# A change to a kernel

A Trainium2 kernel in raw Bass. Each change is traced through the code before it is run; then its result is given, and at the end why.

## The inputs

From the reference program:

~~~python
D_MODEL = 1024
BATCH = 1
SEQ = 256
DEPTH = 2
N_MEM = 256
HEAD_DIM = 64
ROPE_THETA = 500000.0
ROPE_FRACTION = 4
RMS_EPS = 1e-6
NEG_INF = -1e30
TINY = 1e-20
DSA_HEADS = 8
DSA_IDX_HEADS = 8
DSA_IDX_DIM = 32
DSA_TOPK = 256
DSA_QBLOCK = 128
MOBA_HEADS = 8
MOBA_BLOCK = 256
MOBA_TOPK = 3
MOBA_QBLOCK = 32
NSA_HEADS = 16
NSA_GROUPS = 4
NSA_CMP_LEN = 32
NSA_CMP_STRIDE = 16
NSA_SEL_LEN = 64
NSA_SEL_TOPK = 16
NSA_WINDOW = 512
NSA_QBLOCK = 32
NSA_FORCE = 1e4
MEM_HEADS = 4
MEM_HEAD_DIM = 128
D_FF = ((8 * D_MODEL + 3 * 256 - 1) // (3 * 256)) * 256
AB_SIZES = (DSA_HEADS * HEAD_DIM, HEAD_DIM, HEAD_DIM, DSA_IDX_HEADS * DSA_IDX_DIM, DSA_IDX_DIM, DSA_IDX_HEADS, MOBA_HEADS * HEAD_DIM, MOBA_HEADS * HEAD_DIM, MOBA_HEADS * HEAD_DIM)
AB_WIDTH = sum(AB_SIZES)
AB_MIX_WIDTH = (DSA_HEADS + MOBA_HEADS) * HEAD_DIM
C_SIZES = (NSA_HEADS * HEAD_DIM,) + (NSA_GROUPS * HEAD_DIM,) * 6 + (NSA_HEADS * 3,)
C_WIDTH = sum(C_SIZES)
C_MIX_WIDTH = NSA_HEADS * HEAD_DIM
def setup_inputs(seed=0):
    out = dict(first_inputs(seed))
    for name, value in second_inputs(seed + 1).items():
        if name != "x":
            out[name + "_2"] = value
    return out
def setup_inputs(seed=0):
    import zlib
    import numpy as np
    out = dict(_drawn_inputs(seed))
    spreads = {}
    factors = {'norm_mem': 8.0,
     'norm_mem_src': 7.384,
     'dsa_q_norm': 8.0,
     'dsa_k_norm': 8.0,
     'moba_q_norm': 8.0,
     'moba_k_norm': 8.0,
     'nsa_q_norm': 8.0,
     'nsa_kcmp_norm': 8.0,
     'nsa_ksel_norm': 8.0,
     'nsa_kwin_norm': 8.0,
     'nsa_cmp_pos_k': 7.731,
     'mem_q_norm': 8.0,
     'mem_k_norm': 8.0,
     'gm_ln_b_2': 20.39,
     'mla_q_norm_g_2': 8.0,
     'mla_kv_norm_g_2': 4.918,
     'hg_norm_g_2': 23.431,
     'ffn_norm_g_2': 3.654,
     'gm_ln_g_2': 8.0,
     'gm_b_s_2': 2.682,
     'ff_conv_b_2': 8.0}
    for name, (base, spread) in spreads.items():
        noise = np.random.default_rng([zlib.crc32(name.encode()), seed]).standard_normal(out[name].shape)
        drawn = base * np.exp(spread * noise) if base else spread * noise
        out[name] = jnp.asarray(drawn.astype(out[name].dtype))
    for name, factor in factors.items():
        out[name] = (out[name] * factor).astype(out[name].dtype)
    return out
~~~

## The kernel

This version passes the check below. Parts that the changes do not touch are left out, as marked.

~~~python
from contextlib import ExitStack
import numpy as np
import concourse.bass as bass
from concourse import mybir
F32 = mybir.dt.float32
I32 = mybir.dt.int32
ALU = mybir.AluOpType
ACT = mybir.ActivationFunctionType
AX_X = mybir.AxisListType.X
P = 128
TOK = 256
TT = TOK // P
D = 1024
DK = D // P
HD = 64
# ... lines 16 to 24 left out
MEM_HEADS, MEM_DIM = 4, 128
# ... lines 26 to 37 left out
HALVES = (slice(0, P), slice(P, TOK))
class Linear:
    def __init__(self, name, kind, K, N, freer):
        self.name, self.kind, self.K, self.N, self.freer = name, kind, K, N, freer
def ffn_tail(tag):
    return [Linear("up" + tag, "S", DK, 2 * FT, "dve"), Linear("down" + tag, "S", FT, DK, "dve")]
def make_plan():
# ... lines 45 to 65 left out
        else:
            plan += [Linear("hg_f", "S", DK, 8, "act"), Linear("hg_q", "S", DK, 8, "dve"),
                     Linear("hg_v", "T", DK, 8, "dve"),
                     Linear("hg_g", "F", DK, 8, "act"), Linear("hg_o", "F", DK, DK, "dve")]
        plan += [Linear(f"cup{i}", "S", DK, 2 * FT, "dve"), Linear(f"cdown{i}", "S", FT, DK, "dve")]
    tile = group = pairs = 0
    freed = {"dve": 0, "act": 0}
    who, used, counts = [], [], [0, 0]
    for lin in plan:
# ... lines 75 to 80 stand in the diff
            places += [PANEL] * len(lin.panels)
            engines += ["dve"] * len(lin.panels)
        if lin.kind == "S":
            grows = lin.grows = lin.K < lin.N or lin.name.startswith("hg")
            if lin.name.startswith("hg"):
                lin.units = [("half", (0, 1))] if lin.name == "hg_f" else []
                lin.units += [("pair", (n, n + 1)) for n in range(2 * len(lin.units), lin.N, 2)]
            elif lin.name.startswith("gm_u"):
                lin.units = [("pair", (n, n + 1)) if n in GM_PAIRED else ("one", (n + e,))
                             for n in range(0, lin.N, 2) for e in range(1 if n in GM_PAIRED else 2)]
# ... lines 91 to 96 left out
            else:
                lin.units = [("pair", (n, n + 1)) for n in range(0, lin.N - TAIL, 2)]
                lin.units.append(("tail", tuple(range(lin.N - TAIL, lin.N))))
# ... lines 100 to 105 left out
            for kind, ns in lin.units:
                for n in ns:
                    lin.at[n] = group + len(places)
                    if kind != "pair":
                        places.append([(group + len(places)) % 2])
# ... lines 111 to 119 left out
        lin.groups = len(places)
        for engine, place in zip(engines, places):
# ... lines 122 to 126 left out
    last, waits = {}, []
    for g, place in enumerate(used):
        need = {}
        for bank in place:
# ... lines 131 to 144 left out
PLAN, FREER, TILES, USED, BANK_WAITS = make_plan()
# ... lines 146 to 175 left out
NORM_NSA = (NSA_HEADS + 2 * NSA_GROUPS) * HD
# ... lines 177 to 187 left out
HID, TM, QT = 0, 5632, 11008
QRT, KT, KWT, OT, PB, PT, MEMS = QT + 2048, QT + 4096, QT + 6144, QT + 7168, QT + 9216, QT + 10752, QT + 11776
ARENA = MEMS + 2 * DK * TOK
def build(nc, stream, adaw_d, crow_d, xin, memin, cols_d, rows_d, gmrows_d, gmws_d, cmpw_d, consts_d, pos_d, out_d):
    with ExitStack() as ctx:
# ... lines 193 to 208 left out
        stat = sb("stat", [P, 7, 56])
        att_s = sb("att_s", [P, 3, 3, 2])
        pair01 = ctx.enter_context(nc.psum_tensor("pair01", [P, 2, 512], F32))
# ... lines 212 to 214 left out
        banks = [pair01[:, 0, :], pair01[:, 1, :], *singles, pair56[:, 0, :], pair56[:, 1, :], bank7]
# ... lines 216 to 221 left out
        def sem(name):
            if name not in sems:
                sems[name] = ctx.enter_context(nc.semaphore(name))
            return sems[name]
# ... lines 226 to 243 left out
        tm = view(TM, TT, 2688)
# ... lines 245 to 249 left out
        memT, mT = view(MEMS, DK, TOK), view(MEMS + DK * TOK, DK, TOK)
# ... lines 251 to 294 left out
        def add_units(tag, pairs, make):
            first = len(units)
# ... lines 297 to 351 left out
        U_MEM0 = add_units("mem0", 2, mem_unit)
        U_NSA = [add_units("nsa", 8, nsa_units(kind)) for kind in range(3)]
        U_MEM1 = add_units("mem1", 2, mem_unit)
# ... lines 355 to 423 left out
        for lin in PLAN.values():
# ... lines 425 to 446 left out
        def _(pool):
# ... lines 448 to 486 left out
            pool.wait_ge(sem("freed_dve"), FREER[PLAN["hg_q"].g0 + PLAN["hg_q"].groups - 1][1])
# ... lines 488 to 493 left out
        def _(pe):
            seen, released = [0], [0]
            def mm(out, lhsT, rhs, start, stop):
                return nc.tensor.matmul(out, lhsT, rhs, start=start, stop=stop)
            def tile(t, n=1):
                d = t // SLAB
                while seen[0] <= d:
                    pe.wait_ge(sem(f"slab_in{seen[0] % RING}"), 16 * (seen[0] // RING + 1))
                    seen[0] += 1
                at = t % (RING * SLAB) * P
                return ring[:, at:at + n * P]
            def release(ins, free, t):
                n = t // SLAB - released[0]
                if n > 0 and free:
                    ins.then_inc(sem("slab_used"), n)
                    released[0] += n
            def bank_free(g):
                for engine, n in BANK_WAITS[g].items():
                    if engine == "dve" and n in HALF_FREED:
                        pe.wait_ge(sem("x_half"), HALF_FREED[n])
                    else:
                        pe.wait_ge(sem("freed_" + engine), n)
            def linear(name, moving, ready=None, after=None, norm=None, head=0):
# ... lines 517 to 519 left out
                def whole(n):
# ... lines 521 to 527 left out
                    last.then_inc(sem("mm_done"), 1)
                def half(n, first, i):
# ... lines 530 to 540 left out
                    if i == 1:
                        last.then_inc(sem("mm_done"), 1)
# ... lines 543 to 555 left out
                elif lin.kind == "T":
                    for p in range(0, lin.N, 4):
                        w = min(4, lin.N - p)
                        for tt in range(TT):
# ... lines 560 to 566 left out
                            last.then_inc(sem("mm_done"), 1)
# ... lines 568 to 571 left out
            def panels(name, ready):
                lin = PLAN[name]
                t, g = lin.tile0, lin.g0
                for tt in range(TT):
# ... lines 576 to 581 left out
                    last.then_inc(sem("mm_done"), 1)
                for u, (t, g) in enumerate(lin.panels):
# ... lines 584 to 601 left out
                    product(5, 1, lambda j: h[:, 2 * j + 1, HALVES[0]], given(0, 1)).then_inc(sem("panel_first"), 1)
                    if u == 0:
                        pe.wait_ge(sem("moving_summed"), MOVING_SUMS[name] + 1)
                    else:
                        pe.wait_ge(sem("freed_dve"), FREER[g - 1][1])
# ... lines 607 to 611 left out
                    product(3, 0, lambda j: h[:, 2 * j + 1, HALVES[1]], summed(3)).then_inc(sem("mm_done"), 1)
            def seven(name, moving, sums, ready, sums_done, norm=None, after=None):
# ... lines 614 to 626 left out
                def whole(t, g):
# ... lines 628 to 631 left out
                    last.then_inc(sem("mm_done"), 1)
                def pair(p, t, g):
# ... lines 634 to 672 left out
                    ins.then_inc(sem("mm_done"), 1)
                p = 0
                for kind, ns in lin.units:
# ... lines 676 to 682 left out
                    else:
                        for i in range(TT):
                            for at in range(len(ns)):
# ... lines 686 to 688 left out
                                elif kind == "tail":
                                    bank = banks[LATE[at]]
                                    if at == 0:
                                        pe.wait_ge(sem("freed_dve"), FREER[g - 1][1])
                                        before = lambda: norm_sum(norm, 0)
                                last = half(at, i, t + at * lin.K, bank, kind == "half", before)
                                if i == 1:
                                    last.then_inc(sem("mm_done"), 1)
# ... lines 697 to 708 left out
            def norm_sum(name, i):
# ... lines 710 to 715 left out
                mm(out, ones, h[:, DK - 1, HALVES[i]], False, True).then_inc(sem("sum_done"), 1)
# ... lines 717 to 732 left out
            def turns(name, ready=None, value=1):
                first, jobs = turn_sets[name]
# ... lines 735 to 742 left out
            def memory_products(i):
                emitted = [0]
                def more():
# ... lines 746 to 748 left out
                    tt, k = divmod(n % (2 * DK), DK)
                    g, w = lin.g0 + tt, lin.N
                    if n == 0:
                        pe.wait_ge(sem("mT_done"), i + 1)
                    if k == 0:
                        bank_free(g)
                    last = mm(banks[SPARE][:, 0:w * P], mT[:, k, tt * P:tt * P + P], tile(lin.tile0 + k * w, w),
                              k == 0, k == DK - 1)
                    release(last, tt == 0 and k == 0, lin.tile0)
                    if k == DK - 1:
                        last.then_inc(sem("mm_done"), 1)
                return more
            def latent_products(n):
# ... lines 762 to 764 left out
                t, g = lin.tile0, lin.g0 + max(n - 2, 0)
                bank_free(g)
                if n < 2:
                    for m in range(lin.N):
                        for k in range(lin.K):
                            last = mm(banks[SPARE][:, m * TOK:m * TOK + TOK], tile(t + m * lin.K + k),
                                      (ckvT if n else cqT[:, k, :]), k == 0, k == lin.K - 1)
                else:
                    last = mm(banks[SPARE][:, :], ckvT[:, HALVES[n - 2]], tile(t, 4), True, True)
                last.then_inc(sem("mm_done"), 1)
            def latent_read(u):
                if u == U_MLA[0] + 3 * TT:
                    pe.wait_ge(sem("freed_act"), FREER[PLAN["mla_knc"].g0][1])
# ... lines 778 to 785 stand in the diff
                        operands(u)
                    if u >= 2:
                        pe.wait_ge(sem("scores_read"), u - 1)
                    for e in range(2):
                        parts = un["s"][e]
                        for i, (q, k) in enumerate(parts):
                            ins = mm(spair[u % 2][:, e, 0:un["nk"]], q, k, i == 0, i == len(parts) - 1)
                    ins.then_inc(sem("scores_done"), 1)
                def turn_p(u):
# ... lines 795 to 797 left out
                    if u > behind:
                        pe.wait_ge(sem("pT_copied"), u - behind)
                    tb = banks[TB[u % 2 * behind]]
                    if nk < P:
                        for e in range(2):
                            ins = mm(tb[0:nk, e * TOK:e * TOK + P], pb[:, u % 3, e, 0:nk], ident, True, True)
# ... lines 804 to 809 left out
                def values(u):
                    un = units[u]
                    kp = min(un["nk"], P)
                    if u == U_MLA[0] + 2 * TT:
                        pe.wait_ge(sem("freed_act"), FREER[PLAN["mla_vb"].g0 + TT - 1][1])
                    pe.wait_ge(sem("pT_copied"), u + 1)
                    if u >= 2:
                        pe.wait_ge(sem("o_read"), u - 1)
                    ob = banks[OB[u % 2]]
                    for e in range(2):
                        vs = un["v"][e]
                        out = ob[HD * e:HD * e + HD, 0:P] if un["dv"] == HD else ob[:, e * P:e * P + P]
                        for kt, v in enumerate(vs):
                            ins = mm(out, v, pT[0:kp, u % 2, 2 * e + kt, :], kt == 0, kt == len(vs) - 1)
                    ins.then_inc(sem("o_done"), 1)
                scores(first)
                for i in range(first, last_unit + 3):
                    if i + 1 < last_unit:
                        scores(i + 1)
                    if between is not None:
                        between(i - first)
                    if behind and first <= i - 2 < last_unit:
                        turn_p(i - 2)
                    if i - 3 >= first:
                        values(i - 3)
                    if not behind and first <= i - 2 < last_unit:
                        turn_p(i - 2)
            def down(name, norm):
                def ready(at, k, half):
                    if name in ("down0", "down1"):
                        if k:
                            pe.wait_ge(sem("hid_up"), (FT - 1) * int(name[-1]) + k)
                        else:
                            pe.wait_ge(sem("freed_dve"), FREER[PLAN["up" + name[-1]].g0 + 1][1])
                    else:
                        pe.wait_ge(sem("hid_done"), FT * int(name[-1]) + k + 1)
                seven(name, lambda k: hid[:, k, :], downT, ready, MOVING_SUMS[name] + len(PLAN[name].ktiles), norm)
            def ffn(i, norm):
                ready = h_ready(f"ffn{i}")
                seven(f"up{i}", lambda k: h[:, k, :], upT[i],
                      lambda at, k, half: at is not None and ready(at, k, half),
                      MOVING_SUMS[f"up{i}"] + 1)
# ... lines 852 to 863 stand in the diff
                pe.wait_ge(sem("ones_set"), 1)
                for n, k in enumerate((0, 1, 4, 5)):
                    pe.wait_ge(sem("first_added"), n // 2 + 1)
                    last = mm(banks[SUMB][:, 0:TOK], ones, h[:, k, :], n == 0, n == 3)
                last.then_inc(sem("sum_done"), 1)
                pe.wait_ge(sem("const_in"), 16)
                def idx_batch(b):
                    if b >= 1:
                        pe.wait_ge(sem("idx_relu"), 2 * b)
                    for i in range(2):
                        for a in range(2):
                            r = 32 * (2 * (b % 2) + a)
                            last = mm(banks[SB[a]][:, i * TOK:i * TOK + TOK], qrT[r:r + 32, i, b // 2 * P:b // 2 * P + P],
# ... lines 877 to 879 left out
                def ab_between(group):
                    if group == 1:
                        for k in range(DK):
                            norm_part("mem", k)
                    if group == 2:
                        turns("idx", "idx_rope")
                    if group == 3:
                        pe.wait_ge(sem("turn_copied"), turn_sets["idx"][0] + 2)
                    if 3 <= group < 7:
                        idx_batch(group - 3)
                    if group in (5, 7, 9):
                        turns(f"ab{group // 2 - 2}", "ab_rope", group // 2 - 1)
                linear("ab_in", lambda k: h[:, k, :], first_ready, ab_between)
# ... lines 893 to 895 left out
                pe.wait_ge(sem("freed_dve"), FREER[lin.g0 + lin.groups - 1][1])
# ... lines 897 to 946 left out
                pe.wait_ge(sem("freed_dve"), FREER[lin.g0 + lin.groups - 1][1])
# ... lines 948 to 955 left out
                for i in range(LAYERS2):
# ... lines 957 to 979 left out
                    elif i % 3 == 1:
# ... lines 981 to 996 left out
                        pe.wait_ge(sem("freed_dve"), FREER[g][1])
                        pe.wait_ge(sem("freed_act"), FREER[PLAN["mla_knb"].g0 + 1][1])
# ... lines 999 to 1099 left out
        def _(act):
            seq = [0]
            def link(ins):
                seq[0] += 1
                ins.then_inc(sem("act_chain"), 1)
                act.wait_ge(sem("act_chain"), seq[0])
# ... lines 1106 to 1111 left out
            def whole_squares(name, src, dst):
# ... lines 1113 to 1116 left out
                for k in range(DK):
                    if name == "mix0" and k == DK // 2:
                        act.wait_ge(sem("x_in2"), 16)
                    nc.scalar.activation(dst[:, k, :], src[:, k, :], ACT.Square).then_inc(sem("sq_done"), 1)
                root(name, slice(0, TOK), 0)
            def first_copy(g, e):
                act.wait_ge(sem("mm_done"), g + 1)
                nc.scalar.copy(e[:, 7, :], banks[USED[g][0]][:, 0:P]).then_inc(sem("first_copied"), 1)
            def squares(name, shift=None, ebuf=None):
                lin = PLAN[SOURCE[name]]
                late = lin.g0 + lin.groups - DK
                for k in range(DK - TAIL):
# ... lines 1129 to 1131 left out
                    act.wait_ge(sem("freed_dve"), FREER[g][1])
                    nc.scalar.activation(h[:, k, :], x[:, k, :], ACT.Square).then_inc(sem("sq_done"), 1)
                for i in range(TT):
                    for n in range(TAIL):
# ... lines 1136 to 1138 left out
                        else:
                            act.wait_ge(sem("freed_dve"), FREER[late + k][1])
# ... lines 1141 to 1147 left out
            def turn_copies(name):
                first, jobs = turn_sets[name]
# ... lines 1150 to 1154 left out
            def memory_out(i, n):
                lin = PLAN[f"memk{i}" if n < 2 else f"memva{i}"]
                g, c, w = lin.g0 + n % 2, 512 * (n // 2), lin.N * P
                act.wait_ge(sem("mm_done"), g + 1)
                nc.scalar.copy(tm[:, n % 2, c:c + w], banks[SPARE][:, 0:w]).then_inc(sem("freed_act"), 1)
            def attention(first, last_unit, between=None):
                def probs(u):
                    un = units[u]
                    act.wait_ge(sem("max_done"), u + 1)
                    for e in range(2):
                        p = pb[:, u % 3, e, 0:un["nk"]]
                        ins = nc.scalar.activation(p, p, ACT.Exp, bias=att_s[:, u % 3, 0, e:e + 1],
                                                   accum_out=att_s[:, u % 3, 1, e:e + 1])
                    ins.then_inc(sem("exp_done"), 1)
                def copy_p(u):
                    un = units[u]
                    nk = un["nk"]
                    act.wait_ge(sem("pT_done"), u + 1)
                    if u >= 2:
                        act.wait_ge(sem("o_done"), u - 1)
                    tb = banks[TB[0 if between is not None else u % 2]]
                    if nk == TOK:
                        ins = nc.scalar.copy(pT[:, u % 2, :, :].rearrange("p a q -> p (a q)"), tb[:, :])
                    else:
                        kp = min(nk, P)
                        ins = nc.scalar.copy(pT[0:kp, u % 2, 0:4:2, :],
                                             tb[0:kp, :].rearrange("p (a q) -> p a q", a=4)[:, 0:4:2, :])
                    ins.then_inc(sem("pT_copied"), 1)
                for i in range(first, last_unit + 2):
                    if i < last_unit:
                        probs(i)
                    if i - 2 >= first:
                        copy_p(i - 2)
                    if between is not None:
                        between(i - first)
            def roots(before, value, src, n, scale, after):
                act.wait_ge(sem(before), value)
                nc.scalar.activation(src, src, ACT.Sqrt, bias=EPS_COL[0:n], scale=scale).then_inc(sem(after), 1)
            def gates(name, ebuf):
                lin = PLAN[name]
                act.wait_ge(sem("mm_done"), lin.g0 + 1)
                nc.scalar.activation(hid[:, 0, :], banks[USED[lin.g0][0]][:, 0:TOK], ACT.Silu
                                     ).then_inc(sem("freed_act"), 1)
                for t in range(1, FT):
                    first_copy(lin.g0 + 1 + t, ebuf[:, t % 2])
                    act.wait_ge(sem("freed_dve"), FREER[lin.g0 + 1 + t][1])
                    nc.scalar.activation(hid[:, t, :], ebuf[:, t % 2, 0:2, :].rearrange("p a q -> p (a q)"), ACT.Silu
                                         ).then_inc(sem("gated"), 1)
            def conv(i):
# ... lines 1204 to 1206 left out
                def first_tap(t, w):
# ... lines 1208 to 1210 left out
                    if t in paired:
                        act.wait_ge(sem("freed_dve"), FREER[paired[t]][1])
                        e = list(paired).index(t) % 2
                        source = high[:, e, 2 * w:2 * w + 2, :].rearrange("p a q -> p (a q)")
                    else:
                        act.wait_ge(sem("mm_done"), lin.at[n] + 1)
                        source = banks[USED[lin.at[n]][0]][:, 0:TOK]
# ... lines 1218 to 1220 left out
                def gate(t):
                    if t in paired:
                        act.wait_ge(sem("pair_tapped"), 2 * (tapped + list(paired).index(t)) + 1)
                    else:
                        act.wait_ge(sem("freed_dve"), FREER[lin.at[t]][1])
# ... lines 1226 to 1228 left out
                        first_copy(paired[t], high[:, list(paired).index(t) % 2])
                    if t >= 1:
                        gate(t - 1)
                    if t < FT:
                        first_tap(t, 0)
                        first_tap(t, 1)
            EPS_COL = stat[:, 0, 0:1]
            def memory_keys(i):
# ... lines 1237 to 1243 stand in the diff
            def body():
                act.wait_ge(sem("eps_done"), 1)
                nc.scalar.activation(stat[:, 0, 1:2], EPS_COL, ACT.Square)
                whole_squares("mix0", x, h)
                whole_squares("mem", memT, mT)
                act.wait_ge(sem("cols_in"), 16)
                act.wait_ge(sem("crow_in"), 16)
                nc.scalar.activation(crow[:, :], crow[:, :], ACT.Silu).then_inc(sem("c_done"), 1)
# ... lines 1252 to 1263 left out
                def ab_roots(i):
                    roots("ab_sums", i + 1, stat[:, 1, 0:TT * AB_PARTS[i][1]], P, 1.0 / HD, "ab_root")
# ... lines 1266 to 1309 left out
                for i in range(LAYERS2):
                    if i % 3 == 0:
# ... lines 1312 to 1314 left out
                        for t in range(TT):
                            act.wait_ge(sem("mm_done"), lin.g0 + t + 1)
                            nc.scalar.activation(gm_v[:, t, 0:512], banks[USED[lin.g0 + t][0]][:, :], gelu,
                                                 accum_out=stat[:, 3, 4 * t:4 * t + 1]).then_inc(sem("freed_act"), 1)
                        for u, (_, g) in enumerate(lin.panels):
                            act.wait_ge(sem("panel_first"), len(lin.panels) * n3 + u + 1)
                            nc.scalar.copy(wide[:, 7, :], banks[5][:, 0:TOK]).then_inc(sem("first_copied"), 1)
                            act.wait_ge(sem("freed_dve"), FREER[g][1])
                            for t in range(TT):
                                at = 4 * t + u + 1
                                nc.scalar.activation(
                                    gm_v[:, t, 512 * (u + 1):512 * (u + 2)].rearrange("p (a q) -> p a q", a=2),
                                    wide[:, t:4:2, :], gelu, accum_out=stat[:, 3, at:at + 1]).then_inc(sem("gm_gelu"), 1)
# ... lines 1328 to 1340 left out
                        for kind, ns in lin.units:
                            g = lin.at[ns[0]] if kind == "one" else lin.pairs[p][2]
                            if kind == "one":
                                act.wait_ge(sem("mm_done"), g + 1)
                                nc.scalar.activation(gm_u[:, ns[0], :], banks[USED[g][0]][:, 0:TOK], gelu
                                                     ).then_inc(sem("freed_act"), 1)
                            else:
                                e = high[:, p % 2]
                                first_copy(g, e)
                                act.wait_ge(sem("freed_dve"), FREER[g][1])
# ... lines 1351 to 1358 left out
                    elif i % 3 == 1:
# ... lines 1360 to 1363 left out
                        def heads_out(name, dst, first):
                            lin = PLAN[name]
                            for n in range(lin.N):
                                act.wait_ge(sem("mm_done"), lin.g0 + n + 1)
# ... lines 1368 to 1376 left out
                        def latent_out(n):
# ... lines 1378 to 1380 left out
                            act.wait_ge(sem("mm_done"), g + 1)
# ... lines 1382 to 1384 left out
                    else:
# ... lines 1386 to 1389 left out
                        for t in range(2):
                            act.wait_ge(sem("mm_done"), lin.at[t] + 1)
                            nc.scalar.activation(hg_b[:, t, :], banks[USED[lin.at[t]][0]][:, 0:TOK],
                                                 ACT.Sigmoid).then_inc(sem("freed_act"), 1)
                        for p, (ns, _, g) in enumerate(lin.pairs):
                            e = hg_E[:, p % 2]
                            first_copy(g, e)
                            act.wait_ge(sem("freed_dve"), FREER[g][1])
# ... lines 1398 to 1403 left out
                        for p, (_, _, g) in enumerate(PLAN["hg_q"].pairs):
                            if p >= 1:
                                act.wait_ge(sem("freed_dve"), FREER[g - 1][1])
                            first_copy(g, hg_E[:, (p + 1) % 2])
                        lin = PLAN["hg_g"]
                        def gate_out(t):
                            act.wait_ge(sem("mm_done"), lin.g0 + t + 1)
                            nc.scalar.copy(hg_g[:, t, :], banks[(lin.g0 + t) % 2][:, 0:TOK]
                                           ).then_inc(sem("freed_act"), 1)
                        def gates_silu(t):
                            act.wait_ge(sem("freed_act"), FREER[lin.g0 + t + 3][1])
# ... lines 1415 to 1442 left out
        def _(dve):
            seq = [0]
            def link(ins):
                seq[0] += 1
                ins.then_inc(sem("dve_chain"), 1)
                dve.wait_ge(sem("dve_chain"), seq[0])
            V = nc.vector
            def normalise(name, gain, i):
                cols = HALVES[i]
                dve.wait_ge(sem("root_done"), ROOTS[name] + i + 1)
                V.reciprocal(rstd[:, 1, cols], rstd[:, 0, cols]).then_inc(sem("rstd_read"), 1)
# ... lines 1454 to 1463 left out
            def residual(name, norm, gain, gate=None, between=None, ebuf=None, between_halves=None):
# ... lines 1465 to 1489 left out
                                        ).then_inc(sem("freed_dve"), 1)
# ... lines 1491 to 1495 left out
                        ins.then_inc(sem("freed_dve"), 1)
# ... lines 1497 to 1500 left out
                for n in range(DK - TAIL if lin.kind != "S" else 0):
                    dve.wait_ge(sem("mm_done"), lin.g0 + n + 1)
                    add(n, slice(0, TOK)).then_inc(sem("freed_dve"), 1)
# ... lines 1504 to 1507 left out
                for i in range(TT):
                    for n in range(DK - TAIL, DK):
                        if i == 0:
                            dve.wait_ge(sem("half_done"), TAILS[norm] + n - (DK - TAIL) + 1)
                            add(n, HALVES[0]).then_inc(sem("x_half"), 1)
                            if n == DK - TAIL:
                                add_squares(n - 1, slice(0, TOK), n)
                        else:
                            dve.wait_ge(sem("mm_done"), tail + n + 1)
                            add(n, HALVES[1]).then_inc(sem("freed_dve"), 1)
# ... lines 1518 to 1522 left out
            def weight_sum(base, w, own, m):
# ... lines 1524 to 1533 left out
                def part(i, a, b):
                    at = (base + i * w + a) % turn * P
                    return ring[:, at:at + (b - a) * P].rearrange("p (j q) -> p j q", q=P)
# ... lines 1537 to 1547 left out
            def up_weights():
# ... lines 1549 to 1551 left out
                if q >= 2:
                    dve.wait_ge(sem("mm_done"), UP_PAIRS[q - 2][1] + 1)
# ... lines 1554 to 1559 left out
            def down_weights(name):
# ... lines 1561 to 1565 left out
                if q:
                    dve.wait_ge(sem("down_read" if r < 3 else "mm_done"), 3 * (q - 1) + r + 1 if r < 3 else DOWN_GROUP[q - 1])
# ... lines 1568 to 1586 left out
            def evacuate(name, dst, after=None):
                lin = PLAN[name]
                for n in range(lin.groups):
                    g = lin.g0 + n
                    dve.wait_ge(sem("mm_done"), g + 1)
                    if lin.kind == "T":
                        w = min(4, lin.N - n // 2 * 4) * P
                        V.tensor_copy(dst(n % 2, n // 2 * 512, w), banks[g % 2][:, 0:w]).then_inc(sem("freed_dve"), 1)
                    else:
                        V.tensor_copy(dst(n), banks[g % 2][:, 0:TOK]).then_inc(sem("freed_dve"), 1)
                    if after is not None:
                        after(n)
            def head_sums(name, src, heads, dim, sq, sums, signal):
                lin = PLAN[name]
                dve.wait_ge(sem("freed_dve"), FREER[lin.g0 + lin.groups - 1][1])
# ... lines 1602 to 1630 left out
            def attention(first, last_unit, between=None):
                def maxima(u):
# ... lines 1633 to 1645 left out
                    ins.then_inc(sem("scores_read"), 1)
                    dve.wait_ge(sem("scores_read"), u + 1)
                    V.tensor_reduce(att_s[:, u % 3, 0, :], p, AX_X, ALU.max, negate=True).then_inc(sem("max_done"), 1)
# ... lines 1649 to 1660 left out
                def outputs(u):
# ... lines 1662 to 1664 left out
                    src = ob[:, 0:P] if un["dv"] == HD else ob[:, 0:TOK].rearrange("p (e q) -> p e q", e=2)
# ... lines 1666 to 1680 left out
            def up_tiles(i, early=None):
# ... lines 1682 to 1686 left out
                dve.wait_ge(sem("mm_done"), lin.g0 + 2)
                dve.wait_ge(sem("freed_act"), FREER[lin.g0][1])
                V.tensor_tensor(hid[:, 0, :], banks[USED[lin.g0 + 1][0]][:, 0:TOK], hid[:, 0, :], ALU.mult
                                ).then_inc(sem("freed_dve"), 1)
                ada_tile()
                def gated(t):
# ... lines 1693 to 1696 left out
                    if w:
                        dve.wait_ge(sem("hid_up"), (FT - 1) * i + t)
                        dve.wait_ge(sem("freed_dve"), FREER[lin.g0 + 1][1])
# ... lines 1700 to 1708 left out
                    combined(lin.g0 + 1 + t, ebuf[:, t % 2]).then_inc(sem("freed_dve"), 1)
# ... lines 1710 to 1716 left out
            def conv(i):
# ... lines 1718 to 1728 left out
                def gated(t):
                    if t in paired:
                        dve.wait_ge(sem("pair_tapped"), 2 * (tapped + list(paired).index(t)) + 2)
                    else:
                        dve.wait_ge(sem("freed_dve"), FREER[lin.at[FT + t]][1])
# ... lines 1734 to 1745 left out
                        combined(paired[t], e).then_inc(sem("freed_dve"), 1)
# ... lines 1747 to 1752 left out
                            taps(t, w, banks[USED[lin.at[t + FT * w]][0]], "freed_dve")
# ... lines 1754 to 1778 left out
            def ada_tiles(counts):
                def between(n):
                    for _ in range(counts[n]):
                        ada_tile()
                return between
            def modulation(i, part):
                dve.wait_ge(sem("ada_done"), ADA_T * (i + 1))
                raw = mod[:, i, 3 * DK * part:3 * DK * (part + 1)]
                f = fin[:, part, :]
                V.tensor_scalar(f[:, 0:8], raw[:, 16:24], 1.0, None, ALU.add)
                gain = col(f"mix2_{i}" if part == 0 else f"ffn2_{i}", 0, DK)
                link(V.scalar_tensor_tensor(f[:, 8:16], raw[:, 8:16], 1.0, gain, ALU.add, ALU.mult))
            def memory(i, out):
                q0, k0 = rowt[:, 0:MEM_DIM], rowt[:, MEM_DIM:2 * MEM_DIM]
                sq = view(HID, TT, 512)
                def gain(row):
                    return row.unsqueeze(1).broadcast_to([P, MEM_HEADS, MEM_DIM])
                def part(name, c0, row, sums, sum_sig, root_sig, done):
                    src = tm[:, :, c0:c0 + 512]
                    lin = PLAN[name]
                    dve.wait_ge(sem("freed_" + lin.freer), FREER[lin.g0 + lin.groups - 1][1])
                    link(V.tensor_tensor(sq, src, src, ALU.mult))
                    V.tensor_reduce(sums, sq.rearrange("p t (h d) -> p (t h) d", d=MEM_DIM), AX_X, ALU.add
                                    ).then_inc(sem(sum_sig), 1)
                    dve.wait_ge(sem(root_sig), i + 1)
                    link(V.reciprocal(sums, sums))
                    for t in range(TT):
                        v = src[:, t].rearrange("p (h d) -> p h d", d=MEM_DIM)
                        link(V.tensor_tensor(v, v, sums[:, t * MEM_HEADS:(t + 1) * MEM_HEADS].unsqueeze(2)
                                             .broadcast_to([P, MEM_HEADS, MEM_DIM]), ALU.mult))
                        ins = V.tensor_tensor(v, v, gain(row), ALU.mult)
                    ins.then_inc(sem(done), 1)
# ... lines 1811 to 1822 stand in the diff
                V.memset(stat[:, 0, 0:1], EPS).then_inc(sem("eps_done"), 1)
                V.memset(ones, 1.0).then_inc(sem("ones_set"), 1)
                for n, k in enumerate((0, 4)):
                    dve.wait_ge(sem("sq_done"), SQUARES["mix0"] + k + 4)
                    V.tensor_tensor(h[:, k:k + 2, :], h[:, k:k + 2, :], h[:, k + 2:k + 4, :], ALU.add
                                    ).then_inc(sem("first_added"), 1)
                dve.wait_ge(sem("gain_in"), 16)
                dve.wait_ge(sem("x_in"), 16)
                dve.wait_ge(sem("x_in2"), 16)
                dve.wait_ge(sem("root_done"), ROOTS["mix0"] + 1)
                for i in range(TT):
                    ins = V.reciprocal(rstd[:, 1, HALVES[i]], rstd[:, 0, HALVES[i]])
# ... lines 1835 to 1839 left out
                    for k in range(DK):
                        V.scalar_tensor_tensor(h[:, k, HALVES[i]], x[:, k, HALVES[i]], col("norm_mix0", k),
                                               rstd[:, 1, HALVES[i]], ALU.mult, ALU.mult).then_inc(sem("h_done"), 1)
# ... lines 1843 to 1845 left out
                link(V.tensor_copy(stat[:, 3, 0:2 * TT], posi[:, :]))
                r2 = rtmp[:, 3, :, :]
                for t in range(TT):
                    V.tensor_scalar(r2[:, t, 0:12], freq[:, 0:12], stat[:, 3, t:t + 1], None, ALU.mult)
                    link(V.tensor_scalar(r2[:, t, 12:44], freq[:, 12:44], stat[:, 3, TT + t:TT + t + 1], None,
# ... lines 1851 to 1873 left out
                def memory_norm():
# ... lines 1875 to 1877 left out
                    V.reciprocal(rstd[:, 1, :], rstd[:, 0, :]).then_inc(sem("rstd_read"), 1)
# ... lines 1879 to 1883 left out
                def heads_normed(part, c0, heads, row, sums_sig, root_sig, value, scratch):
                    sums = stat[:, 1, 0:TT * heads]
                    src = tm[:, :, c0:c0 + heads * HD]
                    sq = view(scratch, TT, heads * HD)
# ... lines 1888 to 1930 left out
                def panels(group):
                    lin = PLAN["ab_in"]
                    dve.wait_ge(sem("freed_dve"), FREER[lin.g0 + group][1])
# ... lines 1934 to 1982 left out
                def windows():
                    first, jobs = turn_sets["nsa_c"]
                    dve.wait_ge(sem("turn_copied"), first + len(jobs))
# ... lines 1986 to 1995 left out
                def compressed():
# ... lines 1997 to 2006 left out
                    gain = rowt[0:rows, NORM_NSA:NORM_NSA + HD]
# ... lines 2008 to 2010 left out
                def panels(group):
                    dve.wait_ge(sem("freed_dve"), FREER[PLAN["nsa_in"].g0 + group][1])
# ... lines 2013 to 2024 left out
                    if group == 8:
                        dve.wait_ge(sem("kcmp_turned"), 1)
                        V.tensor_copy(kcmpT, banks[SB[0]][:, 256:256 + rows]).then_inc(sem("kcmp_done"), 1)
                        first, jobs = turn_sets["nsa_q"]
                        dve.wait_ge(sem("turn_copied"), first + len(jobs))
# ... lines 2030 to 2033 left out
                dve.wait_ge(sem("freed_dve"), FREER[lin.g0 + lin.groups - 1][1])
# ... lines 2035 to 2049 left out
                for i in range(LAYERS2):
                    gate, gain = fin[:, 0, 0:DK], fin[:, 1, DK:2 * DK]
                    modulation(i, 1)
                    if i % 3 == 0:
# ... lines 2054 to 2059 left out
                        def panel_out(u, g):
# ... lines 2061 to 2071 left out
                            dve.wait_ge(sem("mm_done"), g + 1)
                            V.tensor_tensor(wide[:, 1:3, :], last, wide[:, 5:7, :], ALU.add
                                            ).then_inc(sem("freed_dve"), 1)
# ... lines 2075 to 2085 left out
                        dve.wait_ge(sem("freed_act"), FREER[lin.g0 + TT - 1][1])
# ... lines 2087 to 2112 left out
                        def gated(m):
# ... lines 2114 to 2117 left out
                            else:
                                dve.wait_ge(sem("freed_act"), FREER[lin.at[2 * m + 1]][1])
# ... lines 2120 to 2128 left out
                            combined(g, high[:, p % 2]).then_inc(sem("freed_dve"), 1)
# ... lines 2130 to 2144 left out
                    elif i % 3 == 1:
                        sums = stat[:, 1, 0:2 * TT]
                        sq = view(HID + 1024, TT, 384)
                        dve.wait_ge(sem("rows_in"), 16 * 8)
                        for w, (name, a, b) in enumerate((("mla_q", 0, MLA_QR), ("mla_kv", MLA_QR, 384))):
                            lin = PLAN[name]
                            for t in range(TT):
                                dve.wait_ge(sem("mm_done"), lin.g0 + t + 1)
                                V.tensor_copy(tm[:, t, a:a + 256], banks[(lin.g0 + t) % 2][:, 0:256]
                                              ).then_inc(sem("freed_dve"), 1)
                                dve.wait_ge(sem("freed_dve"), FREER[lin.g0 + t][1])
# ... lines 2156 to 2172 left out
                        dve.wait_ge(sem("freed_dve"), FREER[PLAN["mla_qr"].g0 + 1][1])
# ... lines 2174 to 2178 left out
                    else:
# ... lines 2180 to 2205 left out
                        for t in range(2):
                            dve.wait_ge(sem("freed_act"), FREER[lin.at[t]][1])
                            forget(t)
                        for p, (_, _, g) in enumerate(lin.pairs):
                            combined(g, hg_E[:, p % 2]).then_inc(sem("freed_dve"), 1)
# ... lines 2211 to 2218 left out
                                          e[:, 0:4, :].rearrange("p s q -> p (s q)")).then_inc(sem("freed_dve"), 1)
# ... lines 2220 to 2268 left out
                        def values_out(g):
                            dve.wait_ge(sem("mm_done"), lin.g0 + g + 1)
                            V.tensor_copy(hg_v[:, g % 2, g // 2 * 512:g // 2 * 512 + 512],
                                          banks[(lin.g0 + g) % 2][:, :]).then_inc(sem("freed_dve"), 1)
# ... lines 2273 to 2341 left out
        lin = PLAN[name]
# ... lines 2343 to 2403 left out
    both = lambda v: np.concatenate([v, v], axis=0)
# ... lines 2405 to 2448 left out
~~~

## The check

Each version is built for the chip and then run in the instruction-level simulator with its race detector on. The run must end, and the outputs must be finite and agree with the reference within bounds. A version can fail by a data race, a semaphore race, a deadlock, NaN or inf, wrong values, a read of memory that it has not written, or a refusal by the build. The simulator fills memory that was never written with NaN and refuses most reads of bytes that still belong to an earlier tile. The race detector takes semaphore waits and drains, with what follows from them, as order. Queue order serves between TensorE's matmuls and transposes, except in the row-tile case below; on another engine it does not order a compute instruction's write after an earlier compute instruction's read, whatever the distance. It also counts as data races, when nothing orders them, two engines on one PSUM bank and 32-partition quadrant, reads included; two matmuls from different row tiles of one tiling mode into one bank and quadrant; and two Pool instructions in which different Q7 cores both read or both write the same 16 partitions, the cores being counted from each operand's start partition. A wait on an engine's compute instruction covers its earlier compute instructions. Most reads of SBUF or PSUM bytes last written under another tensor's name are refused, padding included.

## Change 1, to the kernel above

~~~diff
--- before.py
+++ after.py
@@ -75,6 +75,8 @@
         lin.tile0, lin.g0 = tile, group
         n = {"F": lin.N, "T": 2 * -(-lin.N // 4), "S": 0, "V": TT, "W": 1}[lin.kind]
         places = [[SPARE] if lin.name[:5] in ("memk0", "memk1", "memva") or lin.name in LATENT else [(group + i) % 2] for i in range(n)]
+        if lin.name[:5] == "memvb":
+            places = [[group % 2], [2]]
         engines = [lin.freer] * n
         if lin.kind == "V":
             lin.panels = [(tile + 4 * lin.K * p, group + TT + p - 1) for p in range(1, lin.N // 4)]
@@ -778,8 +780,9 @@
             def memory_read(i):
                 lin = PLAN[f"memva{i}"]
                 pe.wait_ge(sem("freed_act"), FREER[lin.g0 + lin.groups - 1][1])
-            def attention(first, last_unit, between=None, operands=None):
-                behind = 1 if between is None else 0
+            def attention(first, last_unit, between=None, operands=None, behind=None):
+                if behind is None:
+                    behind = 1 if between is None else 0
                 def scores(u):
                     un = units[u]
                     if operands is not None:
@@ -852,12 +855,28 @@
                 down(f"down{i}", norm)
             def memory(i, norm):
                 linear(f"memq{i}", lambda k: h[:, k, :], h_ready(f"mem{i}", "T"))
-                linear(f"memvb{i}", lambda k: mT[:, k, :])
+                lin = PLAN[f"memvb{i}"]
+                def values(first, end):
+                    for n in range(first, end):
+                        tt, k = divmod(n, DK)
+                        if k == 0:
+                            bank_free(lin.g0 + tt)
+                        last = mm(banks[USED[lin.g0 + tt][0]][:, 0:lin.N * P], mT[:, k, HALVES[tt]],
+                                  tile(lin.tile0 + k * lin.N, lin.N), k == 0, k == DK - 1)
+                        release(last, n == 0, lin.tile0)
+                        if k == DK - 1:
+                            last.then_inc(sem("mm_done"), 1)
+                def between(n):
+                    if n == 0:
+                        values(DK + 3, TT * DK)
+                    if n == 3:
+                        pe.wait_ge(sem("freed_dve"), FREER[lin.g0 + TT - 1][1])
+                values(0, DK)
                 turns(f"memq{i}", "memq_normed", i + 1)
+                values(DK, DK + 3)
                 pe.wait_ge(sem("turn_copied"), turn_sets[f"memq{i}"][0] + 2)
-                lin = PLAN[f"memvb{i}"]
-                pe.wait_ge(sem("freed_dve"), FREER[lin.g0 + lin.groups - 1][1])
-                attention(*(U_MEM0, U_MEM1)[i])
+                pe.wait_ge(sem("freed_dve"), FREER[lin.g0][1])
+                attention(*(U_MEM0, U_MEM1)[i], between, behind=1)
                 pe.wait_ge(sem("o_read"), (U_MEM0, U_MEM1)[i][1])
                 linear(f"memo{i}", lambda k: oT[:, k, :], norm=norm)
             def body():
@@ -1237,7 +1256,9 @@
                 roots("memk_sums", i + 1, stat[:, 1, 0:TT * MEM_HEADS], P, 1.0 / MEM_DIM, "memk_root")
                 turn_copies(f"memk{i}")
             def memory(i, norm):
-                roots("memq_sums", i + 1, stat[:, 2, 0:TT * MEM_HEADS], P, 1.0 / MEM_DIM, "memq_root")
+                for t in range(TT):
+                    roots("memq_sums", TT * i + t + 1, stat[:, 2, t * MEM_HEADS:(t + 1) * MEM_HEADS], P,
+                          1.0 / MEM_DIM, "memq_root")
                 turn_copies(f"memq{i}")
                 attention(*(U_MEM0, U_MEM1)[i])
                 squares(norm)
@@ -1811,12 +1832,29 @@
                 dve.wait_ge(sem("rows_in"), 16 * (3 if i == 0 else 7))
                 part(f"memk{i}", 0, k0, stat[:, 1, 0:TT * MEM_HEADS], "memk_sums", "memk_root", "memk_normed")
                 out()
-                evacuate(f"memq{i}", lambda t, c, w: tm[:, t, 1024 + c:1024 + c + w])
-                part(f"memq{i}", 1024, q0, stat[:, 2, 0:TT * MEM_HEADS], "memq_sums", "memq_root", "memq_normed")
+                lin = PLAN[f"memq{i}"]
+                for t in range(TT):
+                    dve.wait_ge(sem("mm_done"), lin.g0 + t + 1)
+                    V.tensor_copy(tm[:, t, 1024:1536], banks[(lin.g0 + t) % 2][:, :]).then_inc(sem("freed_dve"), 1)
+                    dve.wait_ge(sem("freed_dve"), FREER[lin.g0 + t][1])
+                    src, sums = tm[:, t, 1024:1536], stat[:, 2, t * MEM_HEADS:(t + 1) * MEM_HEADS]
+                    v = src.rearrange("p (h d) -> p h d", d=MEM_DIM)
+                    link(V.tensor_tensor(sq[:, t, :], src, src, ALU.mult))
+                    V.tensor_reduce(sums, sq[:, t, :].rearrange("p (h d) -> p h d", d=MEM_DIM), AX_X, ALU.add
+                                    ).then_inc(sem("memq_sums"), 1)
+                    dve.wait_ge(sem("memq_root"), TT * i + t + 1)
+                    link(V.reciprocal(sums, sums))
+                    link(V.tensor_tensor(v, v, sums.unsqueeze(2).broadcast_to([P, MEM_HEADS, MEM_DIM]), ALU.mult))
+                    ins = V.tensor_tensor(v, v, gain(q0), ALU.mult)
+                ins.then_inc(sem("memq_normed"), 1)
                 dve.wait_ge(sem("memq_normed"), i + 1)
                 V.engine_nop().then_inc(sem("rows_used1" if i == 0 else "rows_used3"), 1)
-                evacuate(f"memvb{i}", lambda t, c, w: tm[:, t, 768 + c:768 + c + w])
-                attention(*(U_MEM0, U_MEM1)[i])
+                lin = PLAN[f"memvb{i}"]
+                def late_values(t):
+                    dve.wait_ge(sem("mm_done"), lin.g0 + t + 1)
+                    V.tensor_copy(tm[:, t, 768:1024], banks[USED[lin.g0 + t][0]][:, 0:TOK]).then_inc(sem("freed_dve"), 1)
+                late_values(0)
+                attention(*(U_MEM0, U_MEM1)[i], lambda n: late_values(1) if n == 1 else None)
                 residual(f"memo{i}", f"ffn{i}", col(f"norm_ffn{i}", 0, DK), between_halves=up_weights)
             def body():
                 link(V.memset(stat[:, :, :], 0.0))
~~~

### Trace

1. The hunks, in order.
- Plan: each `memvb` gets `places = [[group % 2], [2]]`. The second group moves from bank `(group+1)%2` to bank 2.
- PE `attention`: `behind` becomes a parameter.
- PE `memory`: `linear(memvb)` is replaced by `values` in three pieces: products 0..7, 8..10, and 11..15 inside `between(0)`. The freed wait for group 1 moves to `between(3)`.
- ACT `memory`: one root becomes two, each on 4 columns of `stat[:, 2]`.
- DVE `memory`: the memq evacuation and norm run per token tile. `late_values(0)` comes before attention and `late_values(1)` in its `between` at n == 1.

2. Plan shapes. `memvb` is kind "T". `late_values` copies 256 columns to 768:1024, and `memory_out` puts `memva` at 512 with `w = lin.N * P`, so N = 2 fits. Then n = 2 * -(-2 // 4) = 2 places, which matches the two new lists and `engines = [lin.freer] * n`. The bookkeeping reads `for bank in place`, and `[2]` has the form of `[SPARE]`. How the left-out lines build `need` is not visible.

3. Does any consumer still assume bank g % 2? `evacuate` did, but it is no longer called for memvb. `late_values` uses `banks[USED[lin.g0 + t][0]]`, and PE writes `banks[USED[lin.g0 + tt][0]]`. Both agree: bank g%2, then bank 2. `memq` keeps (g0+t)%2, as the new DVE copy reads it.

4. Is the product right? n = 0: tt 0, k 0, start true. n = 7: k 7, stop true, mm_done to g0+1. n = 8: tt 1, k 0, start, bank 2. n = 10: k 2. Then n = 11..15: k 3..7, stop, mm_done to g0+2. The pieces 0..8, 8..11, 11..16 cover all 16 once. Between n = 10 and 11 come scores matmuls with start flags. A `first_mm` clears only its own bank and quadrants, per the Trainium skill's PSUM page, so the open group in bank 2 survives if nothing else starts there.

5. Which matmuls run in that gap? `scores(first)` and `scores(first+1)` write `spair[u % 2][:, e, ...]`, a two-bank tensor. The visible pairs are `pair01` and `pair56`, while bank 2 is the first of `singles`. Scores therefore do not touch bank 2.

6. Banks 0 and 1 before scores: memvb group 0 sits in one of them. PE waits `freed_dve >= FREER[lin.g0][1]` before attention. DVE increments in order, so memq's two evacuations are covered too. Group 1 is absent from these banks, so dropping its wait here costs nothing for pair01.

7. Does bank 2 meet attention's other banks? With four score banks, TB and OB share 2, 3, 4 and 7. PE loop with first = F:
- i = F: scores(F+1), between(0) finishes group 1.
- i = F+1: scores(F+2).
- i = F+2: scores(F+3), `turn_p(F)` into TB.
- i = F+3: between(3) waits freed for group 1, then `turn_p(F+1)`, then `values(F)` into OB.

If bank 2 is an OB bank, its first reuse follows the wait. If it is a TB bank, turn_p(F) could meet DVE's copy. The constants are left out. The wait at n == 3 lies exactly before the first OB write, which suits bank 2 in OB, but no printed line proves it.

8. Bank 2 before group 1: `bank_free(lin.g0 + 1)` waits for the previous planned user, if there is one. The mixing attention that used OB earlier must have been read before its output linear; this function has the same pattern with `o_read`. The turns of memq run just before products 8..10, and ACT copies them at that time. If a turn bank were 2, that would be a conflict. The turn bank lines are left out, so this stays the main residue.

9. Weight ring: `tile(tile0 + k*2, 2)` for both tt is the layout of `memory_products`. `release(last, n == 0, tile0)` releases only slabs before tile0, so the tiles survive for tt = 1. Nothing in attention releases; memo does so later, in PE order after product 15.

10. V data: `late_values(1)` writes `tm[:, 1, 768:1024]`, which values(F) may read. between(3) precedes values(F) at i = F+3, and the loop runs to last_unit + 3, so it is reached. `late_values(0)` is covered by the wait on FREER[g0]. Keys lie at 0:512 and queries at 1024:1536, so they are disjoint.

11. Could it hang? DVE at n == 1 waits mm_done g0+2. PE issues that after scores(F+1) and before scores(F+2), which needs only the read of unit F, DVE's first maxima. PE's between(3) needs DVE's n == 1, which needs no PE work after i = F apart from at most early scores. No cycle shows in the printed lines; the DVE loop body is left out. The `freed_dve` count order stays g0, g0+1.

12. TB parity: PE passes `behind=1`, giving `TB[u % 2]`. ACT's call has no `between`, also giving `TB[u % 2]`. `pT_copied` waits use u-1 as before. The explicit parameter is what keeps these equal.

13. Per-tile norm, t = 0: copy, wait freed, square linked, reduce of 4 heads with memq_sums to 2i+1. ACT waits 2i+1, takes the root of columns 0:4 and gives memq_root 2i+1. DVE waits the same number, reciprocal linked, multiply linked, gain multiply. t = 1 uses 2i+2 and columns 4:8. For i = 1 the values are 3 and 4. Counts agree.

14. Hazards on DVE: the sq overwrite after memk's reduce is ordered through memk_sums and memk_root. `sq[:, 0]` and `sq[:, 1]` are disjoint. The t = 0 gain multiply has no increment, but `ins` of t = 1 carries memq_normed, and a wait covers earlier instructions. Shapes [P,4,128] match, and each tensor_tensor has SBUF inputs from partition 0. The PSUM read is a plain copy.

15. mT readers now last into attention. DVE waits mm_done g0+2 inside attention, and ACT's waits on `pT_done` follow product 15 in PE order, before any printed next-layer step.

16. Weighing: no certain fault was found. The riskiest new access is group 1 in bank 2 across turns and early attention; `if n == 3: pe.wait_ge(sem("freed_dve"), ...)` closes it against OB. The turn bank remains unseen. The forecast is a pass, with a PSUM bank race as the main alternative.

Verdict before the run: it passes the check (chance of passing: 77 in 100).

### Result

The version passed the check. It also gave the right result on a Trainium2 chip.

## Why change 1 passed

A near version failed with a data race:

~~~text
PsumBankConflict: PSUM bank conflict (core 0): PE WRITE(pair01) and the earlier DVE READ(pair01) both use PSUM bank 0, partitions 0-31, and nothing orders them: the earlier instruction is DVE instruction #356 and engine PE is only synchronized with DVE instructions through #354.
Prior Instruction I-14480 : DVE TensorCopy wait:S[mm_done]>=25 out=[dt.float32@arena_set+6400:[[26880, 128], [1, 256]]] in=[dt.float32@pair01_set:[[1024, 128], [1, 256]]]  update:S[freed_dve]++1
[cut]
~~~

From that version to this one:

~~~diff
--- before.py
+++ after.py
@@ -76,4 +76,6 @@
         n = {"F": lin.N, "T": 2 * -(-lin.N // 4), "S": 0, "V": TT, "W": 1}[lin.kind]
         places = [[SPARE] if lin.name[:5] in ("memk0", "memk1", "memva") or lin.name in LATENT else [(group + i) % 2] for i in range(n)]
+        if lin.name[:5] == "memvb":
+            places = [[group % 2], [2]]
         engines = [lin.freer] * n
         if lin.kind == "V":
@@ -860,5 +862,5 @@
                         if k == 0:
                             bank_free(lin.g0 + tt)
-                        last = mm(banks[(lin.g0 + tt) % 2][:, 0:lin.N * P], mT[:, k, HALVES[tt]],
+                        last = mm(banks[USED[lin.g0 + tt][0]][:, 0:lin.N * P], mT[:, k, HALVES[tt]],
                                   tile(lin.tile0 + k * lin.N, lin.N), k == 0, k == DK - 1)
                         release(last, n == 0, lin.tile0)
@@ -874,4 +876,5 @@
                 values(DK, DK + 3)
                 pe.wait_ge(sem("turn_copied"), turn_sets[f"memq{i}"][0] + 2)
+                pe.wait_ge(sem("freed_dve"), FREER[lin.g0][1])
                 attention(*(U_MEM0, U_MEM1)[i], between, behind=1)
                 pe.wait_ge(sem("o_read"), (U_MEM0, U_MEM1)[i][1])
@@ -1850,5 +1853,5 @@
                 def late_values(t):
                     dve.wait_ge(sem("mm_done"), lin.g0 + t + 1)
-                    V.tensor_copy(tm[:, t, 768:1024], banks[(lin.g0 + t) % 2][:, 0:TOK]).then_inc(sem("freed_dve"), 1)
+                    V.tensor_copy(tm[:, t, 768:1024], banks[USED[lin.g0 + t][0]][:, 0:TOK]).then_inc(sem("freed_dve"), 1)
                 late_values(0)
                 attention(*(U_MEM0, U_MEM1)[i], lambda n: late_values(1) if n == 1 else None)
~~~

The easiest place to break was the handover of the score banks. `scores` writes columns `0:un["nk"]` of both banks of a two-bank tensor, and `memvb` group 0 stays in bank `group % 2`, which belongs to `pair01`. DVE reads that group in `late_values(0)`. `pe.wait_ge(sem("freed_dve"), FREER[lin.g0][1])` before `attention` orders the read before any score write.

The near version lacked that wait. Its message names a DVE TensorCopy with wait `mm_done>=25`, output at arena 6400 and input in bank 0. Since TM is 5632 and 5632 + 768 = 6400, this is `tm[:, 0, 768:1024]`: token tile 0, group 24. PE wrote `pair01` while synchronized only through DVE instruction #354, and the copy was #356.

Group 1 would have sat in the other bank of `pair01`, read even later, at n == 1. The message does not name that pair; the same conflict there is likely. This version puts it in bank 2, and matmul and copy both take the bank from `USED`. `between(3)` then waits for its copy before `values` first writes an output bank. Which of TB and OB holds bank 2 is not printed; the pass fits OB.

The deciding rule is the check's and the message's: two engines on one PSUM bank and quadrant need an order. The Trainium skill's PSUM page says such a collision is also a hardware error.

The trace in hindsight. The forecast was right. Step 6 decided it: the wait on `FREER[lin.g0][1]` covers group 0 in the score banks, and group 1 is no longer there. That is the wait whose absence the near version shows. Steps 5 and 7 rested on the left-out contents of `spair`, TB and OB, step 8 on the left-out turn banks, step 11 on the left-out DVE loop, and step 15 on an unprinted order of `mT`'s reuse. Step 16 called the n == 3 wait the one that guards the riskiest access; the near run points to the earlier wait of step 6. The pass settles the doubts of steps 7, 8, 11 and 15 for the simulator's check; the chip run gave the right result.

To carry over. When an evacuation is moved into or next to an attention loop that owns fixed PSUM banks, check for each delayed group which bank it occupies and which wait on its copy comes before the loop's first write to that bank.
